# A change to a kernel

A Trainium2 kernel in raw Bass for eight cores. Each change is traced through the code before it is run; then its result is given, and at the end why.

## The inputs

From the reference program:

~~~python
D_MODEL = 1024
BATCH = 8
SEQ = 2048
DEPTH = 2
DEC_BATCH = 128
DEC_SEQ = 1
PAST_LEN = 16384
PAGE_SIZE = 128
D_MIX = D_MODEL
W_A = D_MIX // 2
W_B = D_MIX - W_A
POOL_WINDOWS = (2, 4, 8, 16)
N_POOL_GROUPS = len(POOL_WINDOWS)
POOL_GROUP_DIM = W_A // N_POOL_GROUPS
POOL_BUF = max(POOL_WINDOWS) - 1
CHUNK = 128
N_HEADS_B = 4
HEAD_DIM_B = W_B // N_HEADS_B
D_IN = 2 * W_A + 3 * W_B
EPS = 1e-6
kernel_name = "hymba_pool_chunkmlp_step"
def setup_inputs(seed: int = 0) -> dict:
    key = jax.random.key(seed)
    ks = jax.random.split(key, 12)
    nrm = jax.random.normal
    return {
        "x_prompt": nrm(ks[0], (BATCH, SEQ, D_MODEL), jnp.float32),
        "x_sample": nrm(ks[1], (DEC_BATCH, DEC_SEQ, D_MODEL), jnp.float32),
        "state_pool": nrm(ks[2], (DEPTH, DEC_BATCH, POOL_BUF, W_A), jnp.float32),
        "norm_g": 1.0 + 0.1 * nrm(ks[3], (DEPTH, D_MODEL), jnp.float32),
        "w_in": nrm(ks[4], (DEPTH, D_MODEL, D_IN), jnp.float32) * D_MODEL ** -0.5,
        "w_pool": nrm(ks[5], (DEPTH, N_POOL_GROUPS, POOL_GROUP_DIM, POOL_GROUP_DIM), jnp.float32) * POOL_GROUP_DIM ** -0.5,
        "pool_scale": 1.0 + 0.1 * nrm(ks[6], (DEPTH, W_A), jnp.float32),
        "v_norm_g": 1.0 + 0.1 * nrm(ks[7], (DEPTH, W_B), jnp.float32),
        "w_s": nrm(ks[8], (DEPTH, N_HEADS_B, CHUNK, CHUNK), jnp.float32) * CHUNK ** -0.5,
        "b_s": 1.0 + 0.1 * nrm(ks[9], (DEPTH, N_HEADS_B, CHUNK), jnp.float32),
        "w_out": nrm(ks[10], (DEPTH, D_MIX, D_MODEL), jnp.float32) * D_MIX ** -0.5,
        "final_norm_g": 1.0 + 0.1 * nrm(ks[11], (D_MODEL,), jnp.float32),
    }
~~~

## The kernel

This version passes the check below. Parts that the changes do not touch are left out, as marked.

~~~python
import numpy as np
from contextlib import ExitStack
import concourse.bass as bass
import concourse.mybir as mybir
from concourse.bass_utils import run_bass_kernel_spmd
F32 = mybir.dt.float32
BF16 = mybir.dt.bfloat16
AF = mybir.ActivationFunctionType
ALU = mybir.AluOpType
AX = mybir.AxisListType
PE, ACT, DVE, POOL, SP = "tensor", "scalar", "vector", "gpsimd", "sync"
ENGS = (PE, ACT, DVE, POOL, SP)
NCORES = 8
D = 1024
SEQ = 2048
WA = 512
WB = 512
DIN = 2560
NS = 16
PB = 15
EPS = 1e-6
RD = D ** -0.5
RV = 128 ** -0.5
TPG = 4
GT = TPG * 128
NG = SEQ // GT
NSLOT = 8
NT = SEQ // 128
NHB = 3
HALO = 16
AW = HALO + GT
NCPK = 16 + 8 + 64
C_AIN, C_AGATE, C_U, C_V, C_BGATE = 0, 512, 1024, 1536, 2048
WINDOWS = (2, 4, 8, 16)
def _flat(xs):
    out = []
    for x in xs:
        if isinstance(x, (list, tuple)):
            out.extend(_flat(x))
        else:
            out.append(x)
    return out
class Buf:
    __slots__ = ("name", "writer", "readers")
    def __init__(self, name):
        self.name = name
        self.writer = None
        self.readers = []
class Op:
    __slots__ = ("eng", "fn", "deps", "dma", "tok", "used", "group")
    def __init__(self, eng, fn, dma=None, group=False):
        self.eng = eng
        self.fn = fn
        self.deps = []
        self.dma = dma
        self.group = group
        self.tok = None
        self.used = False
class Sched:
    def __init__(self):
        self.ops = {e: [] for e in ENGS}
        self.all = []
    def emit(self, eng, fn, reads=(), writes=(), deps=(), dma=None, group=False):
        op = Op(eng, fn, dma, group)
        reads = _flat(reads)
        writes = _flat(writes)
        dd = []
        for b in reads:
            if b.writer is not None:
                dd.append(b.writer)
        for b in writes:
            dd.extend(b.readers)
            if b.writer is not None:
                dd.append(b.writer)
        dd.extend(d for d in deps if d is not None)
        seen = set()
        for d in dd:
            if d is op or id(d) in seen:
                continue
            if d.eng == PE and eng == PE and d.dma is None:
                continue
            seen.add(id(d))
            d.used = True
            op.deps.append(d)
        for b in reads:
            b.readers.append(op)
        for b in writes:
            b.writer = op
            b.readers = []
        self.ops[eng].append(op)
        self.all.append(op)
        return op
    def resolve(self):
        keys = {}
        dma_cnt = {}
        group_ops = {}
        for e in ENGS:
            cnt = 0
            for op in self.ops[e]:
                if op.dma is not None:
                    dma_cnt[op.dma] = dma_cnt.get(op.dma, 0) + 16
                    op.tok = (op.dma, dma_cnt[op.dma])
                    keys[op.dma] = None
                    if op.group:
                        group_ops.setdefault(op.dma, []).append(op)
                elif op.used:
                    cnt += 1
                    op.tok = (e, cnt)
                    keys[e] = None
        for k, ops in group_ops.items():
            for op in ops:
                op.tok = (k, dma_cnt[k])
        return keys
    def run_engine(self, e, h, sems):
        waited = {}
        for op in self.ops[e]:
            for d in op.deps:
                key, val = d.tok
                if waited.get(key, 0) < val:
                    h.wait_ge(sems[key], val)
                    waited[key] = val
            ins = op.fn(h)
            if op.dma is not None:
                ins.then_inc(sems[op.dma], 16)
            elif op.used:
                ins.then_inc(sems[e], 1)
class Banks:
    def __init__(self, tensors, tag):
        self.t = tensors
        self.bufs = [Buf(f"{tag}{i}") for i in range(len(tensors))]
        self.nxt = 0
    def alloc(self):
        i = self.nxt
        self.nxt = (self.nxt + 1) % len(self.t)
        return self.t[i], self.bufs[i]
def build_program():
    nc = bass.Bass("TRN2", target_bir_lowering=False)
    S = Sched()
    def din(name, shape):
        return nc.dram_tensor(name, list(shape), F32, kind="ExternalInput").ap()
    def dout(name, shape):
        return nc.dram_tensor(name, list(shape), F32, kind="ExternalOutput").ap()
    x_d = din("x", [SEQ, D])
    xs_d = din("xs", [NS, D])
    st_d = din("st", [2, NS, PB, WA])
    win_d = din("win_h", [2, 5, 128, 4096])
    wpool_d = din("wpool_h", [2, 128, 512])
    psc_d = din("pool_scale", [2, WA])
    vng_d = din("vng_h", [2, 128, WB])
    bsr_d = din("bsr_h", [128, 258])
# ... lines 151 to 158 left out
    ys_d = dout("ys", [NS, D])
    pp_d = dout("pp", [2, PB, WA])
    pso_d = dout("pso", [2, NS, PB, WA])
    cvp_d = dout("cvp", [2, 128, WB])
    cvs_d = dout("cvs", [2, NS, WB])
    with ExitStack() as es:
        def sb(name, shape, dt):
            return es.enter_context(nc.sbuf_tensor(name, list(shape), dt))
        def ps(name, shape, dt):
            return es.enter_context(nc.psum_tensor(name, list(shape), dt))
# ... lines 169 to 200 left out
        hTs = sb("hTs", [128, 8, NS], BF16)
        wb = sb("wb", [NS, 16], F32)
        ws00 = wb[:, 0:8].rearrange("p (l g o) -> p l g o", l=2, g=4)
        bs0 = wb[:, 8:16].rearrange("p (l g o) -> p l g o", l=2, g=4)
        smp = sb("smp", [128, D], F32)
        smpb = sb("smpb", [128, D], BF16)
        Q = [slice(32 * q, 32 * q + NS) for q in range(4)]
        xs_sb = smp[Q[0], :]
        ssum = smp[Q[1], :]
        ains = smp[Q[2], 0:512]
        sga_s = smp[Q[2], 512:1024]
        s_s = smp[Q[3], 0:512]
        sgb_s = smp[Q[3], 512:1024]
        vns = vnf[Q[0], :]
        tmp_s = vnf[Q[1], :]
        psc_bc = vnf[Q[2], :]
        sq_s = vnf[Q[3], :]
        hbs = smpb[Q[1], :]
        mixs = smpb[Q[2], :]
        ds_s = smpb[Q[3], 0:512]
# ... lines 221 to 236 left out
        bankT = Banks(pT, "pT")
        bankF = Banks(pF, "pF")
        B = {}
        ALIAS = {
# ... lines 241 to 246 left out
        def buf(name):
            if name in ALIAS:
                return [buf(n) for n in ALIAS[name]]
            if name not in B:
                B[name] = Buf(name)
            return B[name]
        ctr = {"c": 0, "c4": 0, "ok": 0, "dk": 0}
        def nxt_ctr(k):
            v = ctr[k]
            ctr[k] += 1
            return v
        def _okey():
            return f"out{nxt_ctr('ok')}"
        def ldma(out_ap, in_ap, wbuf, deps=(), eng=SP):
            return S.emit(eng, lambda h, o=out_ap, i=in_ap: h.dma_start(out=o, in_=i), writes=[wbuf],
                          dma=f"c{nxt_ctr('dk')}", deps=deps)
        def load_tile(t, deps=(), eng=SP):
            slot = t % NSLOT
            r0 = t * 128
            return S.emit(eng, lambda h, s=slot, r=r0: h.dma_start(out=xg[:, s, :], in_=x_d[r:r + 128, :]),
                          writes=[buf(f"x{slot}")], dma=f"xl{slot}" if eng == SP else f"xp{slot}", deps=deps)
        def bc(row, n=128):
            return row.broadcast_to([n, row.shape[1]])
        stage_ops = []
        WIN_ORDER = (C_V, C_AIN, C_AGATE, C_BGATE, C_U)
        PIECES = {(0, C_V): 4, (0, C_AIN): 2}
        wop = {}
        def wdma(out_ap, in_ap, wb, key, deps=()):
            wop[key] = S.emit(POOL, lambda h, o=out_ap, i=in_ap: h.dma_start(out=o, in_=i), writes=[wb], dma=key, deps=deps)
        def load_win(l, cb):
            src = win_d[l, cb // 512].rearrange("p (k e) -> p k e", k=8)
            n = PIECES.get((l, cb), 1)
            for j in range(n):
                ks = slice(j * 8 // n, (j + 1) * 8 // n)
                wdma(win[l][:, cb // 512, ks, :], src[:, ks, :], wbufs(l, cb, ks.start, ks.stop), f"w{l}_{cb}_{j}")
        def wbufs(l, cb, k0=0, k1=8):
            return [buf(f"win{l}_{cb}_{q}") for q in range(k0 // 2, k1 // 2)]
        def load_wpool(l):
            wdma(wpool[:, l, :, :], wpool_d[l].rearrange("c (g d) -> c g d", g=4), buf(f"wpool{l}"), f"wpool{l}")
        def load_wout(l, halves=(0, 1), deps=()):
            for hf in halves:
                wdma(wout[l][:, hf, :, :], wout_d[l, hf].rearrange("p (k e) -> p k e", k=8),
                     buf(f"wout{l}_{hf}"), f"wout{l}_{hf}", deps)
        def stage(*a, **k):
            stage_ops.append(ldma(*a, **k))
# ... lines 292 to 307 left out
        load_tile(4, eng=POOL)
        load_tile(5, eng=POOL)
        load_wout(0, (1,))
        load_tile(6, eng=POOL)
        load_tile(7, eng=POOL)
# ... lines 313 to 331 left out
        def prep_ws(l):
            stage_ops.append(S.emit(DVE, lambda h: h.tensor_tensor(
                out=wsT[:, l, :, :], in0=wsf[l], in1=mask.unsqueeze(1).broadcast_to([128, 4, 128]), op=ALU.mult),
                reads=[buf(f"wsf{l}"), buf("mask")], writes=[buf(f"wsT{l}")]))
        def prep_bias():
            bb = buf("bsf")
            S.emit(DVE, lambda h: h.tensor_copy(out=bhi, in_=bsf), reads=[bb], writes=[buf("bhi")])
            S.emit(DVE, lambda h: h.tensor_copy(out=bhif, in_=bhi), reads=[buf("bhi")], writes=[buf("bhif")])
            S.emit(DVE, lambda h: h.tensor_tensor(out=bsf, in0=bsf, in1=bhif, op=ALU.subtract),
                   reads=[bb, buf("bhif")], writes=[bb])
            S.emit(DVE, lambda h: h.tensor_copy(out=blo, in_=bsf), reads=[bb], writes=[buf("blo")])
            S.emit(DVE, lambda h: h.tensor_scalar(out=bhif, in0=bhi, scalar1=m01[:, 0:1], scalar2=None, op0=ALU.mult),
                   reads=[buf("bhi"), bb, buf("blo")], writes=[buf("bhif")])
            S.emit(DVE, lambda h: h.scalar_tensor_tensor(out=bias2[:, :, :].rearrange("p l i -> p (l i)"), in0=blo,
                                                         scalar=m01[:, 1:2], in1=bhif, op0=ALU.mult, op1=ALU.add),
                   reads=[buf("blo"), buf("bhif"), bb], writes=[buf("bias2")])
        def state_sum(l, g):
            q = slice(32 * g, 32 * g + 32)
            stage_ops.append(S.emit(DVE, lambda h: h.tensor_reduce(
                out=red[q, l, :], in_=st_sb[l][q, 16 - WINDOWS[g]:PB, :].rearrange("p r j -> p j r"), axis=AX.X, op=ALU.add),
                reads=[buf(f"st_sb{l}")], writes=[buf(f"red{l}{g}")]))
        def state_move():
            sv = ssum.rearrange("p (l c) -> p l c", l=2)
            for c in range(8):
                stage_ops.append(S.emit(SP, lambda h, c=c: h.dma_start(out=sv[:, :, 64 * c:64 * c + 64],
                                                                       in_=red[16 * c:16 * c + 16, :, :]),
                                        reads=[buf(f"red{l}{c // 2}") for l in range(2)], writes=[buf(f"ssum_{c}")],
                                        dma=f"c{nxt_ctr('dk')}"))
        def xslot(G, i):
            return (G * TPG + i) % NSLOT
        def xbuf(G, i):
            return buf(f"x{xslot(G, i)}")
        def xap(G, i):
            return xg[:, xslot(G, i), :]
        def rstd_ops(src_ap, src_bufs, n_feat, nparts=128, no_pool=False):
            c = nxt_ctr("c")
            cb_ = buf(f"ssx_{c}")
            S.emit(ACT, lambda h: h.activation(out=junk[0:nparts, 0:n_feat], in_=src_ap, func=AF.Square, scale=RD,
                                               accum_out=ssx[0:nparts, c:c + 1]),
                   reads=list(src_bufs) + [buf("ssx")], writes=[cb_, buf("vscr")])
            rb = buf(f"rsx_{c}")
            if no_pool:
                S.emit(ACT, lambda h: h.activation(out=rsx[0:nparts, c:c + 1], in_=ssx[0:nparts, c:c + 1], func=AF.Sqrt,
                                                   bias=epsb[0:nparts, 0:1]),
                       reads=[cb_, buf("epsb")], writes=[rb])
                S.emit(DVE, lambda h: h.reciprocal(out=rsx[0:nparts, c:c + 1], in_=rsx[0:nparts, c:c + 1]),
                       reads=[rb], writes=[rb])
                return c, rb
            rstd_from(c, cb_, rb, nparts)
            return c, rb
        def rstd_from(c, cb_, rb, nparts=128):
            pool_rsqrt(rsx[0:nparts, c:c + 1], ssx[0:nparts, c:c + 1], nhalf[0:nparts, 0:1], [cb_], [rb])
        def pool_rsqrt(out, ms, expo, rd, wr):
            S.emit(POOL, lambda h: h.tensor_scalar(out=out, in0=ms, scalar1=EPS, scalar2=None, op0=ALU.add), reads=rd, writes=wr)
            S.emit(POOL, lambda h: h.tensor_tensor(out=out, in0=out, in1=expo, op=ALU.pow), reads=wr + [buf("nhalf")],
                   writes=wr)
        def idle_mm(n, dep=None):
            def f(h):
                r = None
                for _ in range(n):
                    r = h.matmul(out=pF[5][:, :], lhsT=mix[:, 0, 0:128], rhs=mix[:, 0, :], start=True, stop=True)
                return r
            S.emit(PE, f, reads=[buf("mix0")], writes=[bankF.bufs[5]], deps=[dep])
        def norm_first(i):
            xa = xap(0, i)
            sq = len(S.all)
            c, rb = rstd_ops(xa, [xbuf(0, i)], D, no_pool=True)
            if i < 2:
                S.emit(DVE, lambda h: h.tensor_scalar(out=hb[:, i % NHB, :], in0=xa, scalar1=rsx[:, c:c + 1], scalar2=None,
                                                      op0=ALU.mult),
                       reads=[xbuf(0, i), rb], writes=[buf(f"hb{i % NHB}")])
            else:
                S.emit(ACT, lambda h: h.activation(out=hb[:, i % NHB, :], in_=xa, func=AF.Copy, scale=rsx[:, c:c + 1]),
                       reads=[xbuf(0, i), rb], writes=[buf(f"hb{i % NHB}")])
            return S.all[sq]
        class Norm:
            def __init__(self, G):
                self.G = G
                self.c0 = ctr["c"]
                ctr["c"] += TPG
            def square(self, i):
                xa = xap(self.G, i)
                c = self.c0 + i
                S.emit(ACT, lambda h: h.activation(out=junk[:, 0:D], in_=xa, func=AF.Square, scale=RD, accum_out=ssx[:, c:c + 1]),
                       reads=[xbuf(self.G, i), buf("ssx")], writes=[buf(f"ssx_{c}"), buf("vscr")])
            def rstd(self, i0=0, n=TPG):
                c = self.c0 + i0
                cs = [buf(f"ssx_{c + j}") for j in range(n)]
                rs = [buf(f"rsx_{c + j}") for j in range(n)]
                pool_rsqrt(rsx[:, c:c + n], ssx[:, c:c + n], nhalf[:, 0:n], cs, rs)
            def scale(self, i):
                xa = xap(self.G, i)
                c = self.c0 + i
                S.emit(ACT, lambda h: h.activation(out=hb[:, i % NHB, :], in_=xa, func=AF.Copy, scale=rsx[:, c:c + 1]),
                       reads=[xbuf(self.G, i), buf(f"rsx_{c}")], writes=[buf(f"hb{i % NHB}")])
        def norm_tr(G, l, i):
            j = i % NHB
            pt, ptb = bankT.alloc()
            def f_tr(h):
                r = None
                for k in range(8):
                    r = h.transpose(out=pt[:, k * 128:(k + 1) * 128], in_=hb[:, j, k * 128:(k + 1) * 128],
                                    identity=ident[:, :])
                return r
            S.emit(PE, f_tr, reads=[buf(f"hb{j}"), buf("ident")], writes=[ptb])
            S.emit(DVE, lambda h: h.tensor_tensor(out=hT[:, :, i * 128:(i + 1) * 128],
                                                  in0=pt[:, :].rearrange("p (k t) -> p k t", k=8),
                                                  in1=gT[:, l, :].unsqueeze(2).broadcast_to([128, 8, 128]), op=ALU.mult),
                   reads=[ptb, buf(f"gT{l}")], writes=[buf(f"hT{i}")])
        def norm_dt(i):
            j = i % NHB
            S.emit(ACT, lambda h: h.dma_start_transpose(out=hT[:, :, i * 128:(i + 1) * 128], in_=hb[:, j, :]),
                   reads=[buf(f"hb{j}")], writes=[buf(f"hT{i}")], dma=f"tr{i}")
        def norm_g(l, i0, n=1):
            hbufs = [buf(f"hT{i}") for i in range(i0, i0 + n)]
            def f(h):
                r = None
                for k in range(8):
                    c = slice(i0 * 128, (i0 + n) * 128)
                    r = h.tensor_scalar(out=hT[:, k, c], in0=hT[:, k, c], scalar1=gT[:, l, k:k + 1], scalar2=None, op0=ALU.mult)
                return r
            S.emit(DVE, f, reads=hbufs + [buf(f"gT{l}")], writes=hbufs)
        HALVES = ((0, 4), (4, 8))
        def proj(l, cb, out_ap, pfb, lhsT, rhs, hbufs, parts=HALVES):
            for k0, k1 in parts:
                def f(h, k0=k0, k1=k1):
                    r = None
                    for k in range(k0, k1):
                        r = h.matmul(out=out_ap, lhsT=lhsT(k), rhs=rhs(k), start=(k == 0), stop=(k == 7))
                    return r
                S.emit(PE, f, reads=hbufs + wbufs(l, cb, k0, k1), writes=[pfb])
        def proj_fm(l, col0, bank=None, parts=HALVES):
            cb = (col0 // 512) * 512
            pf, pfb = bank or bankF.alloc()
            proj(l, cb, pf[:, 0:GT], pfb, lambda k: win[l][:, cb // 512, k, col0 - cb:col0 - cb + 128], lambda k: hT[:, k, :],
                 [buf(f"hT{i}") for i in range(TPG)], parts)
            return pf, pfb
        def proj_tm(l, i, col0, bank=None, parts=HALVES):
            pf, pfb = bank or bankF.alloc()
            proj(l, col0, pf[:, :], pfb, lambda k: hT[:, k, i * 128:(i + 1) * 128],
                 lambda k: win[l][:, col0 // 512, k, :], [buf(f"hT{i}")], parts)
            return pf, pfb
        def colmm(l, lhsT, jobs, reads):
            pf, pfb = bankF.alloc()
            def f(h):
                r = None
                for k in range(8):
                    for q, rhs in enumerate(jobs):
                        w = rhs(k)
                        r = h.matmul(out=pf[Q[q], 0:w.shape[-1]], lhsT=lhsT(k), rhs=w, start=(k == 0), stop=(k == 7))
                return r
            S.emit(PE, f, reads=reads, writes=[pfb])
            return pf, pfb
        def pooling(G, l, g):
            w = WINDOWS[g]
            sl = g % 2
            ab = buf(f"a_sb{sl}")
            ahb = buf(f"a_halo{sl}")
            a = a_sb[:, sl, :]
            PENG = DVE if g >= 2 else POOL
            S.emit(PENG, lambda h: h.tensor_copy(out=a_sb[:, sl, 0:HALO], in_=halo[:, l, g, :]),
                   reads=[buf(f"halo{l}_{g}")], writes=[ahb])
            if g == 0:
                S.emit(POOL, lambda h: h.tensor_tensor(out=d_sb[:, 0, :], in0=a_sb[:, sl, HALO - 1:AW - 1],
                                                       in1=a_sb[:, sl, HALO:AW], op=ALU.subtract),
                       reads=[ab, ahb], writes=[buf("d0")])
                S.emit(POOL, lambda h: h.tensor_copy(out=halo[:, l, g, :], in_=a_sb[:, sl, GT:AW]),
                       reads=[ab], writes=[buf(f"halo{l}_{g}")])
                if G == 0:
                    S.emit(POOL, lambda h: h.memset(d_sb[:, 0, 0:1], 0.0), writes=[buf("d0")])
                return
            T0, T1 = (Tp if g == 1 else Tt)[:, 0, :], (Tp if g == 1 else Tt)[:, 1, :]
            tb = [buf("Tp0"), buf("Tp1")] if g == 1 else [buf("T0"), buf("T1")]
            src, srcb = a, [ab, ahb]
            shift = 1
            c_from = HALO - (w - 1) + 1
            for s_ in range(g + 1):
                dst = (T0, T1)[s_ % 2]
                dstb = tb[s_ % 2]
                S.emit(PENG, lambda h, dst=dst, src=src, c0=c_from, sh=shift: h.tensor_tensor(
                    out=dst[:, c0:AW], in0=src[:, c0:AW], in1=src[:, c0 - sh:AW - sh], op=ALU.add),
                    reads=srcb, writes=[dstb])
                src, srcb = dst, [dstb]
# ... lines 515 to 519 left out
            S.emit(DVE, lambda h, src=src: h.scalar_tensor_tensor(
                out=d_sb[:, g, :], in0=src[:, HALO:AW], scalar=1.0 / w, in1=a_sb[:, sl, HALO:AW],
                op0=ALU.mult, op1=ALU.subtract),
                reads=srcb + [ab], writes=[buf(f"d{g}")])
            if G == 0:
                S.emit(DVE, lambda h, src=src: h.tensor_tensor(out=fix_t[:, :], in0=src[:, HALO:HALO + 16],
                                                               in1=invcnt[:, g, :], op=ALU.mult),
                       reads=srcb + [buf("invcnt")], writes=[buf("fix_t")])
                S.emit(DVE, lambda h: h.tensor_tensor(out=d_sb[:, g, 0:16], in0=fix_t[:, :], in1=a_sb[:, sl, HALO:HALO + 16],
                                                      op=ALU.subtract),
                       reads=[buf("fix_t"), ab], writes=[buf(f"d{g}")])
        def v_stats(l, pf, pfb, sq, sqb, nparts=128):
            S.emit(ACT, lambda h: h.activation(out=sq, in_=pf[0:nparts, :], func=AF.Square, scale=RV), reads=[pfb], writes=[sqb])
            c = nxt_ctr("c4")
            sb_ = buf(f"ss4_{c}")
            S.emit(DVE, lambda h: h.tensor_reduce(out=ss4[0:nparts, c, :], in_=sq.rearrange("p (h d) -> p h d", h=4),
                                                  axis=AX.X, op=ALU.add),
                   reads=[sqb, buf("ss4")], writes=[sb_])
            rb = buf(f"rs4_{c}")
            pool_rsqrt(rs4[0:nparts, c, :], ss4[0:nparts, c, :], nhalf[0:nparts, :], [sb_], [rb])
            return c, rb
        def v_scale(l, pf, pfb, c, rb, out, outb, nparts=128):
            def f(h):
                r = None
                for hh in range(4):
                    s = slice(hh * 128, (hh + 1) * 128)
                    r = h.scalar_tensor_tensor(out=out[:, s], in0=pf[0:nparts, s], scalar=rs4[0:nparts, c, hh:hh + 1],
                                               in1=vg_bc[0:nparts, l, s], op0=ALU.mult, op1=ALU.mult)
                return r
            S.emit(DVE, f, reads=[pfb, rb, buf(f"vg_bc{l}")], writes=[outb])
        def v_tile(G, l, i, pf, pfb):
            c, rb = v_stats(l, pf, pfb, vscr[:, :], buf("vscr"))
            def stage2():
                if not (G == NG - 1 and i == TPG - 1):
                    v_scale(l, pf, pfb, c, rb, vn_sb[:, i, :], buf(f"vn{i}"))
                else:
                    v_scale(l, pf, pfb, c, rb, vnf[:, :], buf("vnf"))
                    S.emit(DVE, lambda h: h.tensor_copy(out=vn_sb[:, i, :], in_=vnf[:, :]), reads=[buf("vnf")],
                           writes=[buf(f"vn{i}")])
                    S.emit(SP, lambda h: h.dma_start(out=cvp_d[l], in_=vnf[:, :]), reads=[buf("vnf")], dma=_okey())
            return stage2
        xsb = buf("xs")
        smp_st = {}
        def transpose_s(src, srcb, q, nk, dst, dstb, l=None):
            pt, ptb = bankT.alloc()
            def f(h):
                r = None
                for k in range(nk):
                    r = h.transpose(out=pt[:, k * NS:(k + 1) * NS], in_=src[:, k * 128:(k + 1) * 128],
                                    identity=ident[Q[q], 32 * q:32 * q + NS])
                return r
            S.emit(PE, f, reads=[srcb, buf("ident")], writes=[ptb])
            pv = pt[:, 0:nk * NS].rearrange("p (k t) -> p k t", k=nk)
            if l is None:
                S.emit(DVE, lambda h: h.tensor_copy(out=dst, in_=pv), reads=[ptb], writes=[dstb])
            else:
                S.emit(DVE, lambda h: h.tensor_tensor(out=dst, in0=pv, in1=gT[:, l, :].unsqueeze(2).broadcast_to([128, 8, NS]),
                                                      op=ALU.mult), reads=[ptb, buf(f"gT{l}")], writes=[dstb])
        def s_square(l):
            c = nxt_ctr("c")
            smp_st[l] = c
            S.emit(ACT, lambda h: h.activation(out=junk[0:NS, 0:D], in_=xs_sb, func=AF.Square, scale=RD, accum_out=ssx[0:NS, c:c + 1]),
                   reads=[xsb, buf("ssx")], writes=[buf(f"ssx_{c}"), buf("vscr")])
        def s_rstd(l):
            c = smp_st[l]
            rstd_from(c, buf(f"ssx_{c}"), buf(f"rsx_{c}"), NS)
        def s_scale(l):
            c = smp_st[l]
            S.emit(ACT, lambda h: h.activation(out=hbs, in_=xs_sb, func=AF.Copy, scale=rsx[0:NS, c:c + 1]),
                   reads=[xsb, buf(f"rsx_{c}")], writes=[buf("hbs")])
            S.emit(SP, lambda h: h.dma_start(out=psc_bc, in_=bc(psc_d[l:l + 1, :], NS)), writes=[buf("psc_bc")],
                   dma=f"pscbc{l}")
        def s_tr(l):
            transpose_s(hbs, buf("hbs"), 1, 8, hTs[:, :, :], buf("hTs"), l)
        S_BLOCKS = (C_V, C_AGATE, C_AIN, C_BGATE)
        def s_proj(l):
            smp_st[l, "p"] = colmm(l, lambda k: hTs[:, k, :],
                                   [lambda k, c=c: win[l][:, c // 512, k, :] for c in S_BLOCKS],
                                   [buf("hTs")] + [b for c in S_BLOCKS for b in wbufs(l, c)])
        def s_a(l):
            pa, pab = smp_st[l, "p"]
            S.emit(ACT, lambda h: h.copy(out=ains, in_=pa[Q[2], :]), reads=[pab], writes=[buf("ains")])
            S.emit(SP, lambda h: h.dma_start(out=pso_d[l][:, PB - 1, :], in_=ains), reads=[buf("ains")], dma=_okey())
            for g in range(4):
                w = WINDOWS[g]
                s = slice(g * 128, (g + 1) * 128)
                S.emit(DVE, lambda h, s=s, w=w: h.tensor_scalar(out=tmp_s[:, s], in0=ains[:, s], scalar1=(1.0 / w - 1.0),
                                                                scalar2=None, op0=ALU.mult),
                       reads=[buf("ains")], writes=[buf("tmp_s")])
            for g in range(4):
                w = WINDOWS[g]
                s = slice(g * 128, (g + 1) * 128)
                S.emit(DVE, lambda h, s=s, w=w, g=g: h.scalar_tensor_tensor(
                    out=ds_s[:, s], in0=ssum[:, l * 512 + g * 128:l * 512 + (g + 1) * 128], scalar=1.0 / w,
                    in1=tmp_s[:, s], op0=ALU.mult, op1=ALU.add),
                    reads=[buf(f"ssum_{c}") for c in range(8)] + [buf("tmp_s")], writes=[buf("ds_s")])
        def s_v(l):
            pv, pvb = smp_st[l, "p"]
            c, rb = v_stats(l, pv, pvb, sq_s, buf("sq_s"), NS)
            v_scale(l, pv, pvb, c, rb, vns, buf("vns"), NS)
            S.emit(SP, lambda h: h.dma_start(out=cvs_d[l], in_=vns), reads=[buf("vns")], dma=_okey())
            def f_s(h):
                r = None
                for hh in range(4):
                    s = slice(hh * 128, (hh + 1) * 128)
                    r = h.tensor_scalar(out=s_s[:, s], in0=vns[:, s], scalar1=ws00[:, l, hh, :], scalar2=bs0[:, l, hh, :],
                                        op0=ALU.mult, op1=ALU.add)
                return r
            S.emit(DVE, f_s, reads=[buf("vns"), buf("ws00"), buf("bs0")], writes=[buf("s_s")])
        def s_gate(l, ab):
            dst, db = ((sga_s, buf("sga_s")), (sgb_s, buf("sgb_s")))[ab]
            pg, pgb = smp_st[l, "p"]
            S.emit(ACT, lambda h: h.activation(out=dst, in_=pg[Q[(1, 3)[ab]], :], func=AF.Silu), reads=[pgb], writes=[db])
        def s_u(l):
            pu, pub = colmm(l, lambda k: hTs[:, k, :],
                            [lambda k, q=q: win[l][:, C_U // 512, k, 128 * q:128 * q + 128] for q in range(4)],
                            [buf("hTs")] + wbufs(l, C_U))
            def f_u(h):
                r = None
                for q in range(4):
                    s = slice(128 * q, 128 * q + 128)
                    r = h.tensor_tensor(out=sgb_s[:, s], in0=pu[Q[q], 0:128], in1=sgb_s[:, s], op=ALU.mult)
                return r
            S.emit(DVE, f_u, reads=[pub, buf("sgb_s")], writes=[buf("sgb_s")])
            S.emit(DVE, lambda h: h.tensor_tensor(out=mixs[:, WA:D], in0=sgb_s, in1=s_s, op=ALU.mult),
                   reads=[buf("sgb_s"), buf("s_s")], writes=[buf("mixs")])
            transpose_s(ds_s, buf("ds_s"), 3, 4, dsT[:, :, :], buf("dsT"))
        def s_pool(l):
            pP, pPb = bankF.alloc()
            def f_pl(h):
                r = None
                for g in range(4):
                    r = h.matmul(out=pP[0:NS, g * 128:(g + 1) * 128], lhsT=dsT[:, g, :], rhs=wpool[:, l, g, :],
                                 start=True, stop=True)
                return r
            S.emit(PE, f_pl, reads=[buf("dsT"), buf(f"wpool{l}")], writes=[pPb])
            S.emit(DVE, lambda h: h.tensor_tensor(out=psc_bc, in0=pP[0:NS, :], in1=psc_bc, op=ALU.mult),
                   reads=[pPb, buf("psc_bc")], writes=[buf("psc_bc")])
            S.emit(DVE, lambda h: h.tensor_tensor(out=mixs[:, 0:WA], in0=psc_bc, in1=sga_s, op=ALU.mult),
                   reads=[buf("psc_bc"), buf("sga_s")], writes=[buf("mixs")])
        def s_mix(l):
            transpose_s(mixs, buf("mixs"), 2, 8, mixTs[:, :, :], buf("mixTs"))
        def s_out(l):
            pf, pfb = colmm(l, lambda k: mixTs[:, k, :],
                            [lambda k, q=q: wout[l][:, q // 2, k, 256 * (q % 2):256 * (q % 2) + 256] for q in range(4)],
                            [buf("mixTs"), buf(f"wout{l}_0"), buf(f"wout{l}_1")])
            def f_o(h):
                r = None
                for q in range(4):
                    s = slice(256 * q, 256 * q + 256)
                    r = h.tensor_tensor(out=xs_sb[:, s], in0=pf[Q[q], 0:256], in1=xs_sb[:, s], op=ALU.add)
                return r
            S.emit(DVE, f_o, reads=[pfb, xsb], writes=[xsb])
        def s_final():
            c, rb = rstd_ops(xs_sb, [xsb], D, nparts=NS)
            S.emit(DVE, lambda h: h.scalar_tensor_tensor(out=xs_sb, in0=xs_sb, scalar=rsx[0:NS, c:c + 1],
                                                         in1=g_bc[0:NS, :], op0=ALU.mult, op1=ALU.mult),
                   reads=[xsb, rb, buf("g_bc2")], writes=[xsb])
            S.emit(SP, lambda h: h.dma_start(out=ys_d[:, :], in_=xs_sb), reads=[xsb], dma=_okey())
        class Finals(Norm):
            def __init__(self, G):
                super().__init__(G)
                self.c1 = ctr["c"]
                ctr["c"] += TPG
            def store(self, i, load_next=None):
                c = self.c0 + i
                xa = xap(self.G, i)
                S.emit(DVE, lambda h: h.scalar_tensor_tensor(out=xa, in0=xa, scalar=rsx[:, c:c + 1], in1=g_bc[:, :],
                                                             op0=ALU.mult, op1=ALU.mult),
                       reads=[xbuf(self.G, i), buf(f"rsx_{c}"), buf("g_bc2")], writes=[xbuf(self.G, i)])
                t = self.G * TPG + i
# ... lines 691 to 696 left out
            def square_half(self, i, hf):
                xa = xap(self.G, i)[:, hf * 512:(hf + 1) * 512]
                c = self.c0 + i if hf else self.c1 + i
                S.emit(ACT, lambda h: h.activation(out=junk[:, 0:512], in_=xa, func=AF.Square, scale=RD,
                                                   accum_out=ssx[:, c:c + 1]),
                       reads=[xbuf(self.G, i), buf("ssx")], writes=[buf(f"ssx_{c}"), buf("vscr")])
            def mean_half(self, i):
                c = self.c1 + i
                S.emit(DVE, lambda h: h.tensor_scalar(out=rsx[:, c:c + 1], in0=ssx[:, c:c + 1], scalar1=EPS,
                                                      scalar2=None, op0=ALU.add),
                       reads=[buf(f"ssx_{c}")], writes=[buf(f"rsx_{c}")])
            def rstd_halves(self, i):
                c, c1 = self.c0 + i, self.c1 + i
                S.emit(ACT, lambda h: h.activation(out=rsx[:, c:c + 1], in_=ssx[:, c:c + 1], func=AF.Sqrt,
                                                   bias=rsx[:, c1:c1 + 1]),
                       reads=[buf(f"ssx_{c}"), buf(f"rsx_{c1}")], writes=[buf(f"rsx_{c}")])
                S.emit(DVE, lambda h: h.reciprocal(out=rsx[:, c:c + 1], in_=rsx[:, c:c + 1]),
                       reads=[buf(f"rsx_{c}")], writes=[buf(f"rsx_{c}")])
            def times_g(self, i, hf):
                slot = xslot(self.G, i)
                s = slice(hf * 512, hf * 512 + 512)
                S.emit(DVE, lambda h: h.tensor_tensor(out=yt[:, i % 2, s], in0=xg[:, slot, s], in1=g_bc[:, s], op=ALU.mult),
                       reads=[xbuf(self.G, i), buf("g_bc2")], writes=[buf(f"yt{i % 2}{hf}")])
            def store_halves(self, i):
                c = self.c0 + i
                t = self.G * TPG + i
                for hf in range(2):
                    s = slice(hf * 512, hf * 512 + 512)
                    yb = buf(f"yt{i % 2}{hf}")
                    rd = [yb, buf(f"rsx_{c}")]
                    if hf:
                        S.emit(DVE, lambda h, s=s: h.tensor_scalar(out=yt[:, i % 2, s], in0=yt[:, i % 2, s],
                                                                   scalar1=rsx[:, c:c + 1], scalar2=None, op0=ALU.mult),
                               reads=rd, writes=[yb])
                    else:
                        S.emit(ACT, lambda h, s=s: h.activation(out=yt[:, i % 2, s], in_=yt[:, i % 2, s], func=AF.Copy,
                                                                scale=rsx[:, c:c + 1]), reads=rd, writes=[yb])
                    S.emit((ACT, SP)[hf], lambda h, s=s: h.dma_start(out=y_d[t * 128:t * 128 + 128, s], in_=yt[:, i % 2, s]),
                           reads=[yb], dma=_okey())
        items = []
        for p in range(NG // 2):
            for l in range(2):
                items += [(2 * p, l), (2 * p + 1, l)]
        def hooks_of(n):
            hk = {}
            if n in (1, 3):
                l = n // 2
                hk["a"] = [lambda: s_square(l)]
                hk["ag"] = [lambda: s_rstd(l)]
                hk["bg"] = [lambda: s_scale(l)]
                hk["o1"] = [lambda: s_tr(l)]
            if n in (2, 4):
                l = n // 2 - 1
                hk["ag"] = [lambda: s_proj(l), lambda: s_a(l), lambda: s_v(l), lambda: s_gate(l, 0), lambda: s_gate(l, 1)]
                hk["bg"] = [lambda: s_u(l)]
                if l == 0:
                    hk["v"] = [lambda: load_wout(1, deps=stage_ops)]
                hk["h3"] = [lambda: s_pool(l)]
                hk["o0"] = [lambda: s_mix(l)]
                hk["o2"] = [lambda: s_out(l)]
            if n == 5:
                hk["v"] = [s_final]
            if n == 0:
                hk["pre"] = [prep_bias]
                hk["bg"] = [lambda: prep_ws(0), load_second]
            if n == 1:
                hk["h0"] = [lambda: prep_ws(1)]
                for j in range(4):
                    hk.setdefault(f"h{j}", []).append(lambda j=j: state_sum(0, 3 - j))
                    hk.setdefault(f"o{j}", []).append(lambda j=j: state_sum(1, 3 - j))
                hk["o3"] += [state_move, prep_end]
            return hk
        def load_second():
            for cb in WIN_ORDER:
                load_win(1, cb)
            load_wpool(1)
        def prep_end():
            ldma(g_bc[:, :], bc(fng_d[0:1, :]), buf("g_bc2"))
            for l in range(2):
                S.emit(SP, lambda h, l=l: h.dma_start(out=pso_d[l][:, 0:PB - 1, :], in_=st_d[l][:, 1:PB, :]), dma=_okey())
        finals = {}
        def run_item(n):
            G, l = items[n]
            nx = items[n + 1] if n + 1 < len(items) else None
            lastG = (G == NG - 1)
            hooks = hooks_of(n)
            prev = finals.get(items[n - 1][0]) if n and items[n - 1][1] == 1 else None
            fin = finals.setdefault(G, Finals(G)) if l == 1 else None
            nrm = Norm(nx[0]) if nx is not None else None
            def at(place):
                for f in hooks.get(place, ()):
                    f()
# ... lines 789 to 804 left out
            if n > 0:
                banks = [None] * TPG
            else:
                for k0 in (2, 4):
                    for i in range(TPG):
# ... lines 810 to 812 left out
            for i in range(TPG):
                pf, pfb = proj_tm(l, i, C_V, banks[i], last)
                st2 = v_tile(G, l, i, pf, pfb)
                if pend is not None:
                    pend()
                elif prev is not None:
                    prev.store(TPG - 1, (TPG - 2, TPG - 1))
                pend = st2
            pend()
# ... lines 822 to 833 left out
            for g in range(4):
                pf, pfb = proj_fm(l, C_AGATE + g * 128)
                S.emit(ACT, lambda h, pf=pf, g=g: h.activation(out=mix[:, g, :], in_=pf[:, 0:GT], func=AF.Silu),
                       reads=[pfb], writes=[buf(f"mix{g}")])
                if nrm is not None and n > 0:
                    nrm.square(g)
            if nrm is not None and n > 0:
                nrm.rstd()
            if lastG:
                pf, pfb = colmm(l, lambda k: hT[:, k, GT - NS:GT],
                                [lambda k, q=q: win[l][:, C_AIN // 512, k, 128 * q:128 * q + 128] for q in range(4)],
                                [buf(f"hT{TPG - 1}")] + wbufs(l, C_AIN))
                S.emit(ACT, lambda h, pf=pf: h.copy(out=vnf[:, 0:128], in_=pf[:, 0:128]), reads=[pfb], writes=[buf("vnf")])
                for q in range(4):
                    S.emit(SP, lambda h, q=q: h.dma_start(out=pp_d[l][:, 128 * q:128 * q + 128],
                                                          in_=vnf[32 * q + NS - PB:32 * q + NS, 0:128]),
                           reads=[buf("vnf")], dma=_okey())
            at("ag")
            def pool_mm(g):
                pf, pfb = bankF.alloc()
                S.emit(PE, lambda h: h.matmul(out=pf[:, 0:GT], lhsT=wpool[:, l, g, :], rhs=d_sb[:, g, :],
                                              start=True, stop=True),
                       reads=[buf(f"d{g}"), buf(f"wpool{l}")], writes=[pfb])
                S.emit(DVE, lambda h: h.scalar_tensor_tensor(
                    out=mix[:, g, :], in0=pf[:, 0:GT], scalar=psc[:, l, g, :], in1=mix[:, g, :],
                    op0=ALU.mult, op1=ALU.mult),
                    reads=[pfb, buf(f"psc{l}"), buf(f"mix{g}")], writes=[buf(f"mix{g}")])
            for hh in range(4):
# ... lines 862 to 869 left out
            def u_mm(hh):
                pf, pfb = proj_fm(l, C_U + hh * 128)
                S.emit(DVE, lambda h: h.tensor_tensor(out=mix[:, 4 + hh, :], in0=pf[:, 0:GT], in1=mix[:, 4 + hh, :],
                                                      op=ALU.mult),
                       reads=[pfb, buf(f"mix{4 + hh}")], writes=[buf(f"mix{4 + hh}")])
            def bias_mm(banks):
                def f(h):
                    r = None
                    for hh in range(4):
                        q = slice(32 * hh, 32 * hh + 2)
                        r = h.matmul(out=banks[hh][0][:, 0:GT].rearrange("p (c i) -> p c i", c=TPG), lhsT=ones[q, :],
                                     rhs=bias2[q, l, :].unsqueeze(1).broadcast_to([2, TPG, 128]), start=True, stop=False)
                    return r
                S.emit(PE, f, reads=[buf("bias2"), buf("ones")], writes=[b for _, b in banks])
            def chunk_mm(hh, pf, pfb):
                def f(h):
                    r = None
                    for c in range(TPG):
                        r = h.matmul(out=pf[:, c * 128:(c + 1) * 128], lhsT=vn_sb[:, c, hh * 128:(hh + 1) * 128],
                                     rhs=wsT[:, l, hh, :], start=False, stop=(c == TPG - 1))
                    return r
                S.emit(PE, f, reads=[buf(f"vn{c}") for c in range(TPG)] + [buf(f"wsT{l}")], writes=[pfb])
                S.emit(DVE, lambda h: h.tensor_tensor(out=mix[:, 4 + hh, :], in0=pf[:, 0:GT], in1=mix[:, 4 + hh, :],
                                                      op=ALU.mult),
                       reads=[pfb, buf(f"mix{4 + hh}")], writes=[buf(f"mix{4 + hh}")])
# ... lines 895 to 906 left out
            def out_mm(i, hf):
                pf, pfb = bankF.alloc()
                for hk in range(2):
                    def f(h, hk=hk):
                        r = None
                        for k in range(4 * hk, 4 * hk + 4):
                            r = h.matmul(out=pf[:, :], lhsT=mix[:, k, i * 128:(i + 1) * 128],
                                         rhs=wout[l][:, hf, k, :], start=(k == 0), stop=(k == 7))
                        return r
# ... lines 916 to 977 left out
        sems = {k: es.enter_context(nc.semaphore(f"s_{k}")) for k in keys}
        with nc.allow_non_contiguous_dma(reason="small strided parameter / state loads"), nc.Block() as block:
            @block.sync
            def _(h):
                run_sync(S, h, sems)
            @block.tensor
            def _(h):
                S.run_engine(PE, h, sems)
            @block.scalar
            def _(h):
                S.run_engine(ACT, h, sems)
            @block.vector
            def _(h):
                S.run_engine(DVE, h, sems)
            @block.gpsimd
            def _(h):
                S.run_engine(POOL, h, sems)
# ... lines 995 to 997 left out
    ops = S.ops[SP]
# ... lines 999 to 1009 left out
_NC_CACHE = {}
def _consts():
    inv = np.zeros((4, 16), dtype=np.float32)
    for g, w in enumerate(WINDOWS):
        for t in range(16):
            inv[g, t] = 1.0 / min(t + 1, w)
    m01 = np.zeros((4, 32, 2), dtype=np.float32)
    m01[:, 0, 0] = m01[:, 1, 1] = 1.0
    ident = np.eye(128, dtype=np.float32)
    mask = np.triu(np.ones((128, 128), dtype=np.float32))
    return ident, np.broadcast_to(inv.reshape(1, 64), (128, 64)), m01, mask
def kernel(x_prompt, x_sample, state_pool, norm_g, w_in, w_pool, pool_scale, v_norm_g, w_s, b_s, w_out,
# ... lines 1022 to 1058 left out
    R = res.results
# ... lines 1060 to 1068 left out
~~~

## The check

Each version is built for the chip and then run in the instruction-level simulator with its race detector on. The run must end, and the outputs must be finite and agree with the reference within bounds. A version can fail by a data race, a semaphore race, a deadlock, NaN or inf, wrong values, a read of memory that it has not written, or a refusal by the build. The simulator fills memory that was never written with NaN and refuses most reads of bytes that still belong to an earlier tile. The race detector takes semaphore waits and drains, with what follows from them, as order. Queue order serves between TensorE's matmuls and transposes, except in the row-tile case below; on another engine it does not order a compute instruction's write after an earlier compute instruction's read, whatever the distance. It also counts as data races, when nothing orders them, two engines on one PSUM bank and 32-partition quadrant, reads included; two matmuls from different row tiles of one tiling mode into one bank and quadrant; and two Pool instructions in which different Q7 cores both read or both write the same 16 partitions, the cores being counted from each operand's start partition. A wait on an engine's compute instruction covers its earlier compute instructions. Most reads of SBUF or PSUM bytes last written under another tensor's name are refused, padding included.

## Change 1, to the kernel above

~~~diff
--- before.py
+++ after.py
@@ -471,8 +471,12 @@
             proj(l, col0, pf[:, :], pfb, lambda k: hT[:, k, i * 128:(i + 1) * 128],
                  lambda k: win[l][:, col0 // 512, k, :], [buf(f"hT{i}")], parts)
             return pf, pfb
-        def colmm(l, lhsT, jobs, reads):
-            pf, pfb = bankF.alloc()
+        def colmm(l, lhsT, jobs, reads, tbank=False):
+            if tbank:
+                pt, pfb = bankT.alloc()
+                pf = pt[:, :].bitcast(F32)
+            else:
+                pf, pfb = bankF.alloc()
             def f(h):
                 r = None
                 for k in range(8):
@@ -595,28 +599,27 @@
         def s_proj(l):
             smp_st[l, "p"] = colmm(l, lambda k: hTs[:, k, :],
                                    [lambda k, c=c: win[l][:, c // 512, k, :] for c in S_BLOCKS],
-                                   [buf("hTs")] + [b for c in S_BLOCKS for b in wbufs(l, c)])
+                                   [buf("hTs")] + [b for c in S_BLOCKS for b in wbufs(l, c)], tbank=True)
         def s_a(l):
             pa, pab = smp_st[l, "p"]
             S.emit(ACT, lambda h: h.copy(out=ains, in_=pa[Q[2], :]), reads=[pab], writes=[buf("ains")])
             S.emit(SP, lambda h: h.dma_start(out=pso_d[l][:, PB - 1, :], in_=ains), reads=[buf("ains")], dma=_okey())
-            for g in range(4):
-                w = WINDOWS[g]
-                s = slice(g * 128, (g + 1) * 128)
-                S.emit(DVE, lambda h, s=s, w=w: h.tensor_scalar(out=tmp_s[:, s], in0=ains[:, s], scalar1=(1.0 / w - 1.0),
-                                                                scalar2=None, op0=ALU.mult),
-                       reads=[buf("ains")], writes=[buf("tmp_s")])
-            for g in range(4):
-                w = WINDOWS[g]
-                s = slice(g * 128, (g + 1) * 128)
-                S.emit(DVE, lambda h, s=s, w=w, g=g: h.scalar_tensor_tensor(
-                    out=ds_s[:, s], in0=ssum[:, l * 512 + g * 128:l * 512 + (g + 1) * 128], scalar=1.0 / w,
-                    in1=tmp_s[:, s], op0=ALU.mult, op1=ALU.add),
-                    reads=[buf(f"ssum_{c}") for c in range(8)] + [buf("tmp_s")], writes=[buf("ds_s")])
+            sv = ssum[:, l * 512:(l + 1) * 512]
+            ssb = [buf(f"ssum_{c}") for c in range(8)]
+            for out, in_, f_w, rd, wr in ((sv, sv, lambda w: 1.0 / w, ssb, [buf(f"ssum{l}")]),
+                                          (tmp_s, ains, lambda w: 1.0 / w - 1.0, [buf("ains")], [buf("tmp_s")])):
+                for g, w in enumerate(WINDOWS):
+                    s = slice(g * 128, (g + 1) * 128)
+                    S.emit(POOL, lambda h, s=s, w=w, out=out, in_=in_, f_w=f_w: h.tensor_scalar(
+                        out=out[:, s], in0=in_[:, s], scalar1=f_w(w), scalar2=None, op0=ALU.mult), reads=rd, writes=wr)
+            S.emit(POOL, lambda h: h.tensor_tensor(out=ds_s, in0=sv, in1=tmp_s, op=ALU.add),
+                   reads=[buf(f"ssum{l}"), buf("tmp_s")], writes=[buf("ds_s")])
         def s_v(l):
             pv, pvb = smp_st[l, "p"]
-            c, rb = v_stats(l, pv, pvb, sq_s, buf("sq_s"), NS)
-            v_scale(l, pv, pvb, c, rb, vns, buf("vns"), NS)
+            smp_st[l, "v"] = v_stats(l, pv, pvb, sq_s, buf("sq_s"), NS)
+        def s_v2(l):
+            pv, pvb = smp_st[l, "p"]
+            v_scale(l, pv, pvb, *smp_st[l, "v"], vns, buf("vns"), NS)
             S.emit(SP, lambda h: h.dma_start(out=cvs_d[l], in_=vns), reads=[buf("vns")], dma=_okey())
             def f_s(h):
                 r = None
@@ -625,15 +628,17 @@
                     r = h.tensor_scalar(out=s_s[:, s], in0=vns[:, s], scalar1=ws00[:, l, hh, :], scalar2=bs0[:, l, hh, :],
                                         op0=ALU.mult, op1=ALU.add)
                 return r
-            S.emit(DVE, f_s, reads=[buf("vns"), buf("ws00"), buf("bs0")], writes=[buf("s_s")])
+            S.emit(POOL, f_s, reads=[buf("vns"), buf("ws00"), buf("bs0")], writes=[buf("s_s")])
         def s_gate(l, ab):
             dst, db = ((sga_s, buf("sga_s")), (sgb_s, buf("sgb_s")))[ab]
             pg, pgb = smp_st[l, "p"]
             S.emit(ACT, lambda h: h.activation(out=dst, in_=pg[Q[(1, 3)[ab]], :], func=AF.Silu), reads=[pgb], writes=[db])
         def s_u(l):
-            pu, pub = colmm(l, lambda k: hTs[:, k, :],
+            smp_st[l, "u"] = colmm(l, lambda k: hTs[:, k, :],
                             [lambda k, q=q: win[l][:, C_U // 512, k, 128 * q:128 * q + 128] for q in range(4)],
-                            [buf("hTs")] + wbufs(l, C_U))
+                            [buf("hTs")] + wbufs(l, C_U), tbank=True)
+        def s_u2(l):
+            pu, pub = smp_st[l, "u"]
             def f_u(h):
                 r = None
                 for q in range(4):
@@ -641,8 +646,9 @@
                     r = h.tensor_tensor(out=sgb_s[:, s], in0=pu[Q[q], 0:128], in1=sgb_s[:, s], op=ALU.mult)
                 return r
             S.emit(DVE, f_u, reads=[pub, buf("sgb_s")], writes=[buf("sgb_s")])
-            S.emit(DVE, lambda h: h.tensor_tensor(out=mixs[:, WA:D], in0=sgb_s, in1=s_s, op=ALU.mult),
+            S.emit(POOL, lambda h: h.tensor_tensor(out=mixs[:, WA:D], in0=sgb_s, in1=s_s, op=ALU.mult),
                    reads=[buf("sgb_s"), buf("s_s")], writes=[buf("mixs")])
+        def s_tr_ds():
             transpose_s(ds_s, buf("ds_s"), 3, 4, dsT[:, :, :], buf("dsT"))
         def s_pool(l):
             pP, pPb = bankF.alloc()
@@ -655,7 +661,7 @@
             S.emit(PE, f_pl, reads=[buf("dsT"), buf(f"wpool{l}")], writes=[pPb])
             S.emit(DVE, lambda h: h.tensor_tensor(out=psc_bc, in0=pP[0:NS, :], in1=psc_bc, op=ALU.mult),
                    reads=[pPb, buf("psc_bc")], writes=[buf("psc_bc")])
-            S.emit(DVE, lambda h: h.tensor_tensor(out=mixs[:, 0:WA], in0=psc_bc, in1=sga_s, op=ALU.mult),
+            S.emit(POOL, lambda h: h.tensor_tensor(out=mixs[:, 0:WA], in0=psc_bc, in1=sga_s, op=ALU.mult),
                    reads=[buf("psc_bc"), buf("sga_s")], writes=[buf("mixs")])
         def s_mix(l):
             transpose_s(mixs, buf("mixs"), 2, 8, mixTs[:, :, :], buf("mixTs"))
@@ -747,8 +753,10 @@
                 hk["o1"] = [lambda: s_tr(l)]
             if n in (2, 4):
                 l = n // 2 - 1
-                hk["ag"] = [lambda: s_proj(l), lambda: s_a(l), lambda: s_v(l), lambda: s_gate(l, 0), lambda: s_gate(l, 1)]
-                hk["bg"] = [lambda: s_u(l)]
+                hk["ag"] = [lambda: s_proj(l), lambda: s_a(l), lambda: s_gate(l, 0), lambda: s_gate(l, 1)]
+                hk["bg"] = [lambda: s_u(l), lambda: s_v(l)]
+                hk["h1"] = [lambda: s_v2(l)]
+                hk["h2"] = [lambda: s_u2(l), s_tr_ds]
                 if l == 0:
                     hk["v"] = [lambda: load_wout(1, deps=stage_ops)]
                 hk["h3"] = [lambda: s_pool(l)]
~~~

### Trace

1. The hunks, in order.
- `colmm`: new `tbank` takes a `bankT` slot and views it with `bitcast(F32)`.
- `s_proj`: uses `tbank=True`.
- `s_a`: eight DVE ops become nine POOL ops; `ssum` is scaled in place under the new name `ssum{l}`; `ds_s = sv + tmp_s`.
- `s_v` splits into `s_v` (`v_stats`) and `s_v2` (`v_scale`, store, `f_s`); `f_s` moves to POOL.
- `s_u` splits into `s_u` (matmuls, `tbank=True`) and `s_u2`; the write of `mixs[:, WA:D]` moves to POOL; `s_tr_ds` is split off.
- `s_pool`: the write of `mixs[:, 0:WA]` moves to POOL.
- Hooks for n = 2, 4: `s_v` moves to "bg", `s_v2` to "h1", `s_u2` and `s_tr_ds` to "h2".

2. Is the bitcast bank wide enough? `norm_tr` writes `pt[:, k*128:(k+1)*128]` for k = 0..7, so 1024 columns of transposed `hb`, 2048 bytes per partition if bf16. As fp32 that is 512 columns. `s_proj` writes `pf[Q[q], 0:512]`, which fits exactly; `s_u` writes 128 columns. The declaration of `pT` is left out. The tensor name is the same under the view.

3. Accumulation in that bank. For k = 0, q = 0..3 each matmul has `start=True` on partitions 0-15, 32-47, 64-79, 96-111, one quadrant each. The Trainium skill, PSUM — Partial Sum Buffer, states that `first_mm` clears the bits per bank × written quadrant and that groups in different quadrants are independent. Earlier transposes leave nothing that survives `start=(k == 0)`.

4. Is a `bankT` slot reused while held? For n = 2 the allocations run: `s_proj` ("ag") slot a, `s_u` ("bg") a+1, `s_tr_ds` ("h2") a+2, `s_mix` ("o0") a+3. The last reader of slot a is `v_scale` at "h1"; that of a+1 is `f_u` in `s_u2`, emitted before `s_tr_ds`. With two slots, `s_tr_ds` takes slot a after "h1" and `s_mix` takes a+1 after "h2"; `writes=[ptb]` collects `b.readers` as waits. The number of `pT` banks and any `norm_tr` call between "ag" and "h2" are left out, so this is not decided further.

5. Two engines on one bank and quadrant of `s_proj`'s result: ACT reads Q[2], Q[1], Q[3], then Q[0] in `v_stats`. DVE reads Q[0] in `v_scale`, which waits on `rb` ← `pool_rsqrt` ← `tensor_reduce` ← the ACT Square. That wait covers the ACT ops before it. The pair is ordered.

6. The in-place scale of `ssum`. Reads `ssum_0..7` wait on the `state_move` DMAs of n = 1. Each op has `writes=[buf("ssum0")]`, so `dd.append(b.writer)` chains g = 0, 1, 2, 3; `emit` drops only PE-to-PE edges. Layer 0 touches columns 0:512, layer 1 columns 512:1024, each once. The values are ssum/w + ains·(1/w − 1) with w = 2, 4, 8, 16, as before apart from rounding. `f_w` is bound by default argument.

7. Operand legality on POOL. `smp`, `vnf`, `smpb` and `wb` are SBUF; no moved op names a PSUM operand, and `f_u` and the `pP` multiply stay on DVE. Two-input start partitions: `sv` and `tmp_s` both 32; `sgb_s` and `s_s` both 96; `psc_bc` and `sga_s` both 64; `vns`, `ws00` and `bs0` all 0. The Trainium skill does not say whether a POOL output may start on a partition other than its input's. The writes to `tmp_s` (64 → 32), `ds_s` (32 → 96), `s_s` (0 → 96) and `mixs` (96 → 64) all shift, so a refusal remains possible.

8. Q7 cores under the check's rule. The Trainium skill, GPSIMD Engine Reference, states that core k serves partitions 16k..16k+15 and that consecutive Pool instructions are not a barrier between cores. The check counts cores from each operand's start partition. Every new operand spans 16 partitions from its own start, so core 0 handles it. A 128-partition operand starting at 0 puts partitions 32-47 on core 2, 64-79 on core 4 and 96-111 on core 6. An unordered pair of a new op and a full-width POOL op that both read, or both write, those partitions counts as a race. The rule names partitions, not bytes.

9. Neighbours on POOL at "ag", n = 2. Just before the hook stands `nrm.rstd()` → `pool_rsqrt(rsx[:, c:c+4], ssx[:, c:c+4], nhalf[:, 0:4], ...)`. Its second op, `tensor_tensor(... op=ALU.pow)`, reads and writes partitions 0-127: core 2 on 32-47. `lastG` is false for G = 0 and emits no POOL op in any case. `s_proj` emits PE only. The next POOL op is `tensor_scalar(out=sv[:, 0:128], in0=sv[:, 0:128])` on `smp[32:48]`, core 0, reading and writing partitions 32-47.

10. Does anything order those two? The new op has `reads=ssb`, `writes=[buf("ssum0")]`. The writers of `ssum_c` are SP DMAs emitted in n = 1 at "o3", before this `pow` exists. `ssum0` has no writer and no reader at its first use. So `run_engine` emits waits only on keys `c…`, and none on the POOL semaphore for the `pow` op. The `ALIAS` table is left out; it is unchanged by the diff, which introduces the name. The `pow` op is `used` by the later `nrm.scale`, on ACT, which does not help POOL. In the printed lines, core 2 and core 0 both read and both write partitions 32-47 with no wait between. In the old code these ops ran on DVE, and the sample-path POOL ops (`rstd_from(..., NS)`, `v_stats(..., NS)`) stayed on partitions 0-15, core 0 in either count.

11. The far side of the chain shows the same pattern. `ds_s` is written on partitions 96-111 by core 0, and `s_s` likewise. The next full-width `pool_rsqrt` or `pooling` op on POOL writes 96-111 by core 6, with deps only on its own `ssx_`, `ss4_` or `a_sb` buffers. Some of these pairs may be ordered through DVE or PE chains, for instance `s_tr_ds` waiting on `ds_s`; the pair of step 10 has no such chain.

12. Remaining places. Inside `f_s`, four ops use disjoint columns, all on core 0. The two `mixs` writes chain through `buf("mixs")`, and `s_mix` waits on the last. `vns` and `psc_bc` live in `vnf`; `s_pool` at "h3" follows `s_tr_ds` at "h2" through `dsT`. All waits point to earlier-emitted ops, so no cycle forms. No space is added.

13. Weighing. A build refusal of a partition-shifted POOL op (step 7) would come first but rests on no stated rule. Reuse of a `bankT` slot (step 4) depends on unprinted lines and would give wrong values only at the end. The pair in step 10 is unordered on every schedule, since no wait exists, and is met at item 2, "ag". The forecast is a data race between the full-width `pow` of `nrm.rstd()` and the first in-place scale of `ssum` on partitions 32-47.

Verdict before the run: it fails with a data race (chance of passing: 27 in 100).

### Result

The version failed with a data race.

~~~text
RaceCondition: Serialization hazard (Pool instruction with Q7 core 2 reading SBUF partitions 32-47 then Pool instruction with Q7 core 0 reading SBUF partitions 32-47): the earlier instruction is Pool instruction #96 and engine Pool is only synchronized with Pool instructions through #95 when the current instruction issues; two Q7 cores both reading, or both writing, the same 16 SBUF partitions at the same time can corrupt data and hang the Pool engine (seen on trn2 hardware). Make the Pool engine wait for the earlier instruction's completion before it issues the current one.
Earlier instruction:
I-5047 :  PL TensorTensor out=[dt.float32@ssx_set+21:[[96, 128], [1, 4]]] in=[dt.float32@ssx_set+21:[[96, 128], [1, 4]], dt.float32@nhalf_set:[[4, 128], [1, 4]]] op=AluOpType.pow  update:S[s_gpsimd]++1
Current instruction:
I-5048 :  PL TensorScalarPtr out=[dt.float32@smp_set+32768:[[1024, 16], [1, 128]]] in=[dt.float32@smp_set+32768:[[1024, 16], [1, 128]], 0.5] op0=AluOpType.mult reverse0=False op1=AluOpType.bypass reverse1=False apply_transpose=False is_tensor_scalar_addr=False is_scalar_tensor_tensor=False is_tensor_tensor_scan=False negate_second_output=False  update:S[s_gpsimd]++1
~~~

## Trying a fix

Step 10 found this pair. Earlier Pool instruction #96, the `pow` of `nrm.rstd()`, puts core 2 on partitions 32-47. The current one, the first `ssum` scale with 0.5, puts core 0 there, with Pool synchronized only through #95. A repair must also cover step 11's return to full width, hence `emit`.

~~~diff
--- before.py
+++ after.py
@@ -74,4 +74,6 @@
                 dd.append(b.writer)
         dd.extend(d for d in deps if d is not None)
+        if eng == POOL and dma is None:
+            dd.extend([o for o in self.ops[POOL] if o.dma is None][-1:])
         seen = set()
         for d in dd:
~~~

Each Pool compute op now waits for the previous one, so `pow`, the scales, `f_s`, the `mixs` products and later full-width ops cannot overlap on different cores. Every added wait points backwards, so no cycle forms, and no space or semaphore is added. An unprinted Pool function that returns no instruction would fail at `then_inc`. The larger risk is a left-out `norm_tr` taking a `bankT` slot while the sample results are held. Both look less likely than a pass. Chance of passing: 82 in 100.

The patched version passed the check.

The pass confirms that the reported fault is gone and showed no other; the patched version was not run on a chip. The new wait cures the overlap but orders more than needed: it also chains full-width Pool ops, such as the `d_sb` subtract and the `halo` copy in `pooling`, which had no wait between them and put the same cores on the same partitions. Waits placed only around the moved 16-partition ops could keep that overlap. The moves to Pool stay. The forecast's `norm_tr` and unprinted-function risks were guesses at left-out lines.

## Why change 1 failed

The rule comes from the message and the check: two Q7 cores must not both read, or both write, the same 16 partitions without a wait or an explicit drain to order the two Pool instructions. `Buf` tracking does not see the reported pair, because the two instructions share no `Buf`. Before the change, `s_a` ran on DVE and the printed 16-partition Pool ops sat on partitions 0-15. The hazard has been seen on trn2; whether the cores meet depends on timing.

The trace in hindsight. The forecast was right. Steps 9 and 10 decided it and gave the reported cores and partitions. The map in step 8, core k on partitions 16k..16k+15, is the case of start partition 0; the count from each operand's start, which the step goes on to use, is the one that decides. Step 11 is false in "deps only on its own `ssx_`, `ss4_` or `a_sb` buffers": `pool_rsqrt` also names `nhalf` and its `rsx_` or `rs4_` outputs, and `pooling` names `halo`, `d0`, `Tp0` and `Tp1`. The possible pairs of step 11 were not reported, as the run stopped at the first fault; the patched version orders them too, since every non-DMA Pool op waits for the one before. The build accepted the partition-shifted Pool ops of step 7. The patched version keeps `tbank=True`, and its pass closes the doubts of steps 2 and 4 for the simulator. Steps 2, 4, 10 (`ALIAS`) and 11 (the next Pool op) rested on left-out lines.

To carry over. When ops move to Pool, count the Q7 cores of each operand from its start partition. Two Pool instructions in which different cores both read, or both write, the same 16 partitions need a wait or an explicit drain that orders them, even when they share no tensor. A 128-partition op next to an op on a 16-partition slice that starts above partition 0 is such a pair wherever both read, or both write, that slice.
